# A change to a kernel

A Trainium2 kernel in raw Bass. Each change is traced through the code before it is run; then its result is given, and at the end why.

## The inputs

From the reference program:

~~~python
D_MODEL = 1024
BATCH = 1
SEQ = 512
DEPTH = 1
D_MIX = D_MODEL
HEAD_SIZE = 64
RWKV_DIM = D_MIX // 2
RWKV_HEADS = RWKV_DIM // HEAD_SIZE
POOL_DIM = D_MIX - RWKV_DIM
POOL_WINDOWS = (2, 4, 8, 16)
POOL_GROUPS = len(POOL_WINDOWS)
POOL_GROUP_DIM = POOL_DIM // POOL_GROUPS
DECAY_LORA = max(32, int(round(1.8 * D_MODEL ** 0.5 / 32)) * 32)
AAA_LORA = max(32, int(round(1.8 * D_MODEL ** 0.5 / 32)) * 32)
GATE_LORA = max(32, int(round(0.6 * D_MODEL ** 0.8 / 32)) * 32)
N_DIR = 2
RWKV_IN = 3 * RWKV_DIM + N_DIR * DECAY_LORA + N_DIR * AAA_LORA + GATE_LORA
D_IN = RWKV_IN + POOL_DIM
RWKV_SPLITS = (RWKV_DIM, 2 * RWKV_DIM, 3 * RWKV_DIM,
               3 * RWKV_DIM + N_DIR * DECAY_LORA,
               3 * RWKV_DIM + N_DIR * DECAY_LORA + N_DIR * AAA_LORA)
GN_EPS = 64e-5
RMS_EPS = 1e-5
N_KEYS = 128
N_EXPERTS = N_KEYS * N_KEYS
PEER_HEADS = 8
PEER_TOPK = 16
PEER_QDIM = 256
PEER_KHALF = PEER_QDIM // 2
PEER_BLOCK = 128
CHUNK = 64
N_PREV_CHUNKS = 8
def setup_inputs(seed=0):
    out = dict(first_inputs(seed))
    for name, value in second_inputs(seed + 1).items():
        if name != "x":
            out[name + "_2"] = value
    return out
def setup_inputs(seed=0):
    import zlib
    import numpy as np
    out = dict(_drawn_inputs(seed))
    spreads = {}
    factors = {'k_k': 3.299,
     'ln_x_w': 3.224,
     'ln_x_b': 3.119,
     'n1_g_2': 5.155,
     'n2_g_2': 5.327,
     'rel_bias_2': 4.732,
     'n3_g_2': 7.283,
     'nf_g_2': 2.781}
    for name, (base, spread) in spreads.items():
        noise = np.random.default_rng([zlib.crc32(name.encode()), seed]).standard_normal(out[name].shape)
        drawn = base * np.exp(spread * noise) if base else spread * noise
        out[name] = __import__('jax').numpy.asarray(drawn.astype(out[name].dtype))
    for name, factor in factors.items():
        out[name] = (out[name] * factor).astype(out[name].dtype)
    return out
~~~

## The kernel

This version passes the check below. Parts that the changes do not touch are left out, as marked.

~~~python
import numpy as np
from contextlib import ExitStack
import concourse.bass as bass
from concourse import mybir
F32 = mybir.dt.float32
F32R = mybir.dt.float32r
U32 = mybir.dt.uint32
ALU = mybir.AluOpType
ACT = mybir.ActivationFunctionType
AX = mybir.AxisListType
P = 128
T = 512
TT = T // P
D = 1024
KD = D // P
HEAD = 64
PAIRS = 4
CHUNK = 64
NCHUNK = T // CHUNK
SUB = 16
DECAY = float(np.exp(-0.5))
# ... lines 22 to 42 left out
V_AT, _at = {}, 0
for _name, _n in VECTORS:
    V_AT[_name] = (_at, _n)
    _at += _n
# ... lines 47 to 53 stand in the diff
    C_AT[_name] = (_at, _n)
    _at += _n
N_CONST = _at
class Signals:
# ... lines 58 to 82 left out
def bcast(ap, axis, n):
    dims = [list(x) for x in ap.ap]
    dims.insert(axis, [0, n])
    return bass.AP(ap.tensor, ap.offset, dims)
# ... lines 87 to 93 left out
class Norm:
    def __init__(self, nc, ctx, tag, x, weight, ones, eps, normed=None, sq=None, arrive=(), width=T):
        def sb(name, *dims):
            return ctx.enter_context(nc.sbuf_tensor(f"{tag}_{name}", [P, *dims], F32))
# ... lines 98 to 113 left out
def gemm(nc, tag, w, kt, operands, nblocks, evacuation, norm=None, early=None, following=None, width=T, slots=SLOT):
    with ExitStack() as ctx:
        signal = Signals(nc, ctx)
        raw = ctx.enter_context(nc.sbuf_tensor(f"{tag}_w", [P, slots, kt, P], F32))
        w_hi = ctx.enter_context(nc.sbuf_tensor(f"{tag}_w_hi", [P, slots, kt, P], F32R))
        w_lo = ctx.enter_context(nc.sbuf_tensor(f"{tag}_w_lo", [P, slots, kt, P], F32R))
# ... lines 120 to 124 left out
        ev.out, ev.done, ev.free, ev.own, ev.half = out, signal(f"{tag}_products"), signal(f"{tag}_banks_free"), signal(
            f"{tag}_own"), signal(f"{tag}_half")
        done = ev.done
        size = 2 if kt <= 8 else 6
        ready = early.n if early else 0
# ... lines 130 to 189 left out
        def _(pe):
            def products(i, b, first_turn=False):
# ... lines 192 to 199 left out
                for k in range(kt):
# ... lines 201 to 209 left out
                    high, low = (early.hi[:, k], early.lo[:, k]) if at_hand else (w_hi[:, s, k], w_lo[:, s, k])
# ... lines 211 to 274 left out
        def _(dve):
            def low(n, count):
# ... lines 277 to 338 left out
    def scalar(self, nc, act, i, b):
        pass
# ... lines 341 to 343 left out
    def vector(self, nc, dve, i, b):
        nc.vector.tensor_tensor(self.dst(i * RING + b), self.out[:, b], self.factor, ALU.mult).then_inc(self.free, 1)
# ... lines 346 to 348 left out
    def vector(self, nc, dve, i, b):
        xb = at_block(self.x, i * RING + b)
        nc.vector.scalar_tensor_tensor(out=xb, in0=self.out[:, b], scalar=float(self.scale), in1=xb,
                                       op0=ALU.mult, op1=ALU.add).then_inc(self.free, 1)
class Swiglu(Evacuation):
    def __init__(self, hi, lo, silu, product, scale):
        self.hi, self.lo, self.silu, self.product, self.factor = hi, lo, silu, product, scale
    def scalar(self, nc, act, i, b):
        if b % 2 == 0:
            act.wait_ge(self.free, RING * i + (RING + b + 1))
            silu = self.silu[:, b // 2]
            nc.scalar.activation(silu, silu, ACT.Silu).then_inc(self.half, 1)
    def vector(self, nc, dve, i, b):
        n, j = i * (RING // 2) + b // 2, b // 2
        if b % 2 == 0:
            nc.vector.tensor_tensor(self.silu[:, j], self.out[:, b], self.factor, ALU.mult).then_inc(self.free, 1)
        else:
            product = self.product[:, j]
            dve.wait_ge(self.half, n + 1)
            nc.vector.tensor_tensor(product, self.out[:, b], self.silu[:, j], ALU.mult).then_inc(self.free, 1)
            dve.wait_ge(self.free, RING * i + (RING + b + 1))
            nc.vector.tensor_tensor(product, product, self.factor, ALU.mult).then_inc(self.own, 1)
            dve.wait_ge(self.own, n * 3 + 1)
            hi = at_block(self.hi, n)
            nc.vector.tensor_copy(hi, product).then_inc(self.own, 1)
            dve.wait_ge(self.own, n * 3 + 2)
            nc.vector.tensor_tensor(at_block(self.lo, n), product, hi.bitcast(F32), ALU.subtract).then_inc(self.own, 1)
            dve.wait_ge(self.own, n * 3 + 3)
# ... lines 377 to 379 left out
    def scalar(self, nc, act, i, b):
        if b % 2 == 0:
            n = i * (RING // 2) + b // 2
            for first in (C_GA, C_GB):
                g = at_block(self.pr, n + first)
                ins = nc.scalar.activation(g, g, ACT.Sigmoid)
            ins.then_inc(self.half, 1)
    def vector(self, nc, dve, i, b):
        if b % 2:
            n = i * (RING // 2) + b // 2
            dve.wait_ge(self.half, n + 1)
            ga, gb = at_block(self.pr, n + C_GA), at_block(self.pr, n + C_GB)
            nc.vector.tensor_tensor(ga, self.out[:, b - 1], ga, ALU.mult)
            nc.vector.tensor_tensor(gb, self.out[:, b], gb, ALU.mult).then_inc(self.free, 2)
            dve.wait_ge(self.free, RING * i + (RING + b + 1))
            nc.vector.tensor_tensor(at_block(self.m, n), ga, gb, ALU.add)
def ffn_out_and_norm(nc, w, a_hi, a_lo, x, scale, weight, consts, eps, store, early):
    with ExitStack() as ctx:
        signal = Signals(nc, ctx)
        def sb(name, *shape, dt=F32):
            return ctx.enter_context(nc.sbuf_tensor(name, [P, *shape], dt))
# ... lines 401 to 542 left out
def front(nc, io, x, x_in, const_sb, consts, vec, ar, bk, v, w_end, saved):
    gate_dram, bonus_dram, pool_dram = (s.rearrange("p (a t) -> p a t", a=PAIRS) for s in saved)
    w, weight = io["w_in"], vec("norm1")
    with ExitStack() as ctx:
        signal = Signals(nc, ctx)
        def sb(name, *shape, dt=F32):
            return ctx.enter_context(nc.sbuf_tensor(name, [P, *shape], dt))
        L = T + 2 * PAD
# ... lines 551 to 553 left out
        K, kk, R = sb("k_blocks", PAIRS, T), sb("kk", PAIRS, T), sb("r_blocks", PAIRS, T)
# ... lines 555 to 563 left out
        up, pool_w = v[:, 0:2].rearrange("p a t -> p (a t)").rearrange("p (a n) -> p a n", a=2), v[:, 3].rearrange("p (g n) -> p g n", g=4)
# ... lines 565 to 567 left out
        two = ctx.enter_context(nc.psum_tensor("front_two", [P, 2, T], F32))
# ... lines 569 to 580 left out
        rested, half_shifted, shifted, own = map(signal, ("rested", "half_shifted", "shifted", "front_own"))
        kk_squares, kk_summed, kk_rooted, kk_inverted, kk_spread, kk_made = map(signal, (
            "kk_squares", "kk_summed", "kk_rooted", "kk_inverted", "kk_spread", "kk_made"))
        tanhed, zs, sigs, halves_made, cums, exps, by_pool, operands, kds = map(signal, (
            "tanhed", "lora_products", "lora_sigmoids", "halves_made", "decay_sums", "decay_exps", "operands_by_pool",
            "operands_made", "kd_summed"))
# ... lines 587 to 651 left out
        def _(pe):
# ... lines 653 to 682 left out
                nc.tensor.matmul(bank[rows], consts("heads")[:, 48:80], kk_sq[:, i % 2], start=True, stop=True
                                 ).then_inc(kk_summed, 1)
            def spread_kk():
# ... lines 686 to 690 left out
                for i in range(PAIRS):
                    rows = slice(32 * i, 32 * i + 32)
                    nc.tensor.matmul(za[:, i // 2, i % 2], sel[rows, :], inv[rows, :], start=True, stop=True).then_inc(kk_spread, 1)
            def lora_products(i):
# ... lines 695 to 704 left out
                for d in range(2):
                    rows = slice(HEAD * d, HEAD * d + HEAD)
# ... lines 707 to 858 left out
        def _(dve):
            a = nc.vector
            o = Own(dve, own)
            def low(n):
# ... lines 863 to 909 left out
            def behind(i):
                dve.wait_ge(keys_scaled, 2 * i + 2)
                a.tensor_tensor(K[:, i], bk[:, 0, 1, i], bk[:, 1, 1, i], ALU.add).then_inc(kds, 1)
                for d in range(2):
# ... lines 914 to 918 left out
                    a.tensor_tensor(bk[:, d, 1, i], bk[:, d, 1, i], cum[:, d], ALU.mult).then_inc(operands, 1)
# ... lines 920 to 945 left out
            def bonus(i):
                dve.wait_ge(bonus_sums, i + 1)
                dve.wait_ge(shifted, made(B_V + i))
                a.tensor_tensor(K[:, i], two_bank("bonus", i), v[:, i], ALU.mult).then_inc(bonuses, 1)
# ... lines 950 to 1013 left out
class OutFirst:
    def __init__(self, nc, ctx, w, pool_src):
        def sb(name, *shape, dt=F32):
            return ctx.enter_context(nc.sbuf_tensor(name, [P, *shape], dt))
# ... lines 1018 to 1023 left out
def recurrence(nc, ar, bk, v, w_end, consts, o, line, lines, first):
    with ExitStack() as ctx:
        signal = Signals(nc, ctx)
        def sb(name, *shape):
# ... lines 1028 to 1044 stand in the diff
        pool_in = [signal(f"pool_again_in{j}") for j in range(2)]
# ... lines 1046 to 1061 stand in the diff
            for i in TURNS:
                for name, ahead, chunks in steps:
                    if i + ahead in chunks:
                        n += 1
                        at[name, i + ahead] = n
            return at
        PE_AT, DVE_AT, ACT_AT = counts(PE_STEPS), counts(DVE_STEPS), counts(ACT_STEPS)
        block = ctx.enter_context(nc.Block())
        def inside(c):
            return 0 <= c < NCHUNK
        def token(c, d):
            return c if d == 0 else NCHUNK - 1 - c
        def at(c, d):
# ... lines 1075 to 1082 stand in the diff
        @block.sync
        def _(sp):
            W = line.shape[1]
            sp.dma_start(bass.AP(lines.tensor, 0, [[P * W, 8], [W, P], [1, W]]),
# ... lines 1087 to 1094 left out
        @block.gpsimd
        def _(gp):
            def place_v(c):
# ... lines 1098 to 1108 stand in the diff
                nc.gpsimd.tensor_copy(first.pool_hi[:, j], first.pool[:, j % 2]).then_inc(pool_rounded, 1)
                gp.wait_ge(pool_rounded, j + 1)
                nc.gpsimd.tensor_tensor(first.pool_lo[:, j], first.pool[:, j % 2], first.pool_hi[:, j].bitcast(F32), ALU.subtract
                                        ).then_inc(pool_parted, 1)
                gp.wait_ge(pool_parted, j + 1)
            def split_unit(u):
                gp.wait_ge(units_in[u], 16)
                nc.gpsimd.tensor_copy(first.w_hi[:, u], first.raw[:, u]).then_inc(w_rounded, 1)
                gp.wait_ge(w_rounded, u + 1)
                nc.gpsimd.tensor_tensor(first.w_lo[:, u], first.raw[:, u], first.w_hi[:, u].bitcast(F32), ALU.subtract).then_inc(w_parted, 1)
# ... lines 1119 to 1139 stand in the diff
                if (name, c) in DVE_AT:
                    pe.wait_ge(by_dve[d], DVE_AT[name, c])
            def scalar(name, c, d):
                if (name, c) in ACT_AT:
                    pe.wait_ge(by_act[d], ACT_AT[name, c])
            def product(out, lhs, rhs, start=True, stop=True):
                return nc.tensor.matmul(out, lhs, rhs, start=start, stop=stop)
            tiles = [(p, h, own, halves[1 - h]) for p in range(PAIRS) for h, own in enumerate(halves)]
            for i in TURNS:
                c, n = i + 1, i + 2
                A, D, Q, C = four(i)
# ... lines 1151 to 1257 stand in the diff
                        for p in range(PAIRS):
# ... lines 1259 to 1278 stand in the diff
            def ready(name, c, d):
# ... lines 1280 to 1286 stand in the diff
                        ready("DD", c, d)
                        copy(pair[:, d, :, 0:3:2], C[:, d]).then_inc(by_act[d], 1)
                    if c < TURNED:
                        for d in both:
# ... lines 1291 to 1306 stand in the diff
                        ready("KG", c, d)
                        copy(KG[:, d], Q[:, d, :, 0]).then_inc(by_act[d], 1)
                    for d in both:
                        ready("D8", c, d)
                        copy(pair[:, d, :, 0], C[:, d, :, 0]).then_inc(by_act[d], 1)
# ... lines 1312 to 1317 stand in the diff
                dve.wait_ge(pe_done[d], PE_AT[name, c])
            def made(name, c, d):
                dve.wait_ge(by_dve[d], DVE_AT[name, c])
            def mask(m):
                return bcast(consts(m), 1, PAIRS)
            t = nc.vector.tensor_tensor
# ... lines 1324 to 1339 stand in the diff
                        t(pair[:, d, :, 1], A[:, d, :, 0], RB[:, d, :, 0], ALU.add).then_inc(by_dve[d], 1)
                if inside(i):
# ... lines 1342 to 1347 stand in the diff
                if inside(c):
                    for d in both:
                        ready("R4", c, d)
                        made("R3", c, d)
# ... lines 1352 to 1373 stand in the diff
                        ends = bcast(w_end[:, d, token(i, d), :], 2, HEAD)
                        if i > 0:
                            t(S[c % 2][:, d], Q[:, d, :, 1], S[i % 2][:, d], ALU.add).then_inc(by_dve[d], 1)
                            made("St", i, d)
                            t(S[c % 2][:, d], S[c % 2][:, d], ends, ALU.mult).then_inc(by_dve[d], 1)
                        else:
                            t(S[1][:, d], Q[:, d, :, 1], ends, ALU.mult).then_inc(by_dve[d], 1)
                if inside(i):
                    for d in both:
                        ready("O", i, d)
                        if i > 0:
# ... lines 1385 to 1394 stand in the diff
        def sb(name, *shape, dt=F32):
            return ctx.enter_context(nc.sbuf_tensor(name, [P, *shape], dt))
        c, sq, inv, epst = sb("centred", PAIRS, T), sb("centred_sq", PAIRS, T), sb("head_inverse", T), sb("gn_eps", 1)
# ... lines 1398 to 1410 left out
        unit_of = {unit: u for u, unit in enumerate(OUT_UNITS)}
# ... lines 1412 to 1422 left out
        def _(gp):
            for p in range(PAIRS):
                if p == 0:
                    gp.wait_ge(loaded[0], 16)
                gp.wait_ge(shifted, p + 1)
                nc.gpsimd.tensor_tensor(bonus[:, p], bonus[:, p], gate[:, p], ALU.mult).then_inc(folded, 1)
        @block.tensor
        def _(pe):
            def mean(p):
# ... lines 1432 to 1434 left out
                nc.tensor.matmul(gn[:, p % 2], consts("heads"), o[:, 0, p], start=True, stop=True).then_inc(means, 1)
            def variance(p):
                pe.wait_ge(squares, p + 1)
                pe.wait_ge(centred, PAIRS - 1)
                rows = slice(32 * p, 32 * p + 32)
                nc.tensor.matmul(gn[rows, 0], consts("heads")[:, 48:80], sq[:, p], start=True, stop=True).then_inc(variances, 1)
            def spread_out(p):
# ... lines 1442 to 1445 left out
                rows = slice(32 * p, 32 * p + 32)
                nc.tensor.matmul(gn[:, (p + 1) % 2], sel[rows, :], inv[rows, :], start=True, stop=True).then_inc(spread, 1)
# ... lines 1448 to 1483 left out
        def _(act):
            def high(u):
# ... lines 1486 to 1488 left out
                nc.scalar.copy(w_hi[:, s], raw[:, s]).then_inc(rounded, 1)
# ... lines 1490 to 1492 left out
            def high_y(p):
                act.wait_ge(y_made, p + 1)
                nc.scalar.copy(hi[:, p], c[:, p]).then_inc(y_hi, 1)
# ... lines 1496 to 1515 left out
        def _(dve):
            a = nc.vector
            def low(u):
# ... lines 1519 to 1598 left out
    for at in range(SLOTS):
# ... lines 1600 to 1637 left out
def experts(nc, w, x, weight, keys, consts, uv_tab, norm_after, ffn_in, ffn_out, ffn_weight, next_w, kept):
    with ExitStack() as ctx:
        signal = Signals(nc, ctx)
        def sb(name, *shape, dt=F32):
            return ctx.enter_context(nc.sbuf_tensor(name, [P, *shape], dt))
# ... lines 1643 to 1701 left out
        scored0, copied0, scored, copied, routed, shifted, exped, own = map(signal, (
            "first_scores", "first_copied", "scores_ready", "scores_copied", "tile_routed", "gate_shifted",
            "gate_exped", "route_own"))
# ... lines 1705 to 1730 left out
        def unit_source(j):
            _, table, block, first, count = UNITS1[j]
            rows = (ffn_in, ffn_out)[table][block * P:(block + 1) * P, first * P:(first + count) * P]
# ... lines 1734 to 2474 left out
def mixer_in(nc, w, x, weight, consts, pr, rope_tables, lines, early, following):
    S_USE, T_USE = bank_table()
    s_users = list(S_USE)
    with ExitStack() as ctx:
        signal = Signals(nc, ctx)
        def sb(name, *shape, dt=F32):
            return ctx.enter_context(nc.sbuf_tensor(f"mix_{name}", [P, *shape], dt))
# ... lines 2482 to 2509 left out
        best, masked, toe_made = map(signal, ("index_best", "mask_made", "bias_made"))
# ... lines 2511 to 2545 left out
        def _(pe):
# ... lines 2547 to 2614 left out
            def weigh(u):
# ... lines 2616 to 2621 left out
                for j in range(t + 1):
                    for hh in range(2):
                        rows = slice(HEAD * hh, HEAD * hh + HEAD)
# ... lines 2625 to 2724 left out
        def _(dve):
            a = nc.vector
            def low(n):
# ... lines 2728 to 2859 left out
        signal = Signals(nc, ctx)
# ... lines 2861 to 2869 left out
def ahead_tensors(nc, ctx, tag, n):
    return [ctx.enter_context(nc.sbuf_tensor(f"{tag}_{name}", [P, n, P], dt)) for name, dt in (("w", F32), ("hi", F32R), ("lo", F32R))]
def swiglu_ffn(nc, tag, x, weight, consts, w_in, w_out, early=None, following=None, final=None):
    with ExitStack() as ctx:
        ahead = Ahead(*ahead_tensors(nc, ctx, f"{tag}_ahead", 6), w_out, 6)
        a = parts(nc, ctx, f"{tag}_a", KF)
        with ExitStack() as inner:
            norm = Norm(nc, inner, f"{tag}_norm", x, weight, consts("ones"), RMS_EPS2)
            silu = inner.enter_context(nc.sbuf_tensor(f"{tag}_silu", [P, 2, T], F32))
            product = inner.enter_context(nc.sbuf_tensor(f"{tag}_product", [P, 2, T], F32))
# ... lines 2880 to 2886 left out
def build(nc, io):
# ... lines 2888 to 2890 left out
    lines = nc.dram_tensor("bias_lines", [8 * P, line.shape[1]], F32).ap()
    saved = [nc.dram_tensor(f"{n}_kept", [P, PAIRS * T], F32).ap() for n in ("gate", "bonus", "pool")]
    x_in = io["x"].rearrange("p (k t) -> p k t", k=KD)
    with ExitStack() as whole:
        const_sb = whole.enter_context(nc.sbuf_tensor("const_sb", [P, N_CONST], F32))
        vec_sb = whole.enter_context(nc.sbuf_tensor("vec_sb", [P, N_VEC], F32))
        def consts(name):
            at, n = C_AT[name]
            return const_sb[:, at:at + n]
# ... lines 2900 to 2904 left out
        with ExitStack() as s1:
            ar = s1.enter_context(nc.sbuf_tensor("ar", [P, 2, 2, PAIRS, T], F32))
            with ExitStack() as early:
                bk = early.enter_context(nc.sbuf_tensor("bk", [P, 2, 2, PAIRS, T], F32))
# ... lines 2909 to 2925 left out
        with ExitStack() as s3:
            def sb(name, shape, dt=F32):
                return s3.enter_context(nc.sbuf_tensor(name, shape, dt))
# ... lines 2929 to 2941 left out
def _shape_constants():
    n = np.arange(P)
    head, tok = n // HEAD, n % HEAD
    same = head[:, None] == head[None, :]
    c = np.arange(HEAD)
    near = (tok[:, None] // SUB) == (c[None, :] // SUB)
    low, up = tok[:, None] > c[None, :], tok[:, None] < c[None, :]
    swap = np.zeros((P, P))
# ... lines 2950 to 2953 left out
        elif j < 16:
            swap[i - 8, i] = 1
    parts = {
# ... lines 2957 to 2965 stand in the diff
    }
    consts = np.concatenate([np.asarray(parts[k], np.float32) for k, _ in CONSTS], axis=1)
    t = np.arange(T)
    inv = [1.0 / (np.minimum(t + w // 2, T) - np.maximum(t - w // 2, 0)) for w in WINDOWS]
    edges = np.concatenate([np.concatenate([i[:PAD], i[T - PAD:]]) for i in inv])
    inv_counts = np.broadcast_to(edges.astype(np.float32)[None, :], (P, 4 * 2 * PAD))
    spread = np.zeros((P, P), np.float32)
# ... lines 2973 to 2975 left out
    freq = np.power(np.float32(500000.0), -np.arange(0, 16, 2, dtype=np.float32) / np.float32(16))
    ang = (t.astype(np.float32)[:, None] * freq[None, :]).astype(np.float32)
    cos, sin = np.cos(ang).T, np.sin(ang).T
    table = np.zeros((P, 2, T), np.float32)
    table[:, 0] = 1
    for h in range(2):
        for half, sign in ((0, -1), (1, 1)):
            rows = slice(HEAD * h + 8 * half, HEAD * h + 8 * half + 8)
            table[rows, 0] = cos
            table[rows, 1] = sign * sin
    return consts, np.ascontiguousarray(inv_counts), spread, table.reshape(P, 2 * T)
def _blocks(w):
    k, n = w.shape
    return np.ascontiguousarray(w.reshape(k // P, P, n // P, P).transpose(2, 1, 0, 3).reshape(n, k))
def _channels(a):
    return a.reshape(-1, P).T
def _widen(w, n):
    return np.concatenate([w, np.zeros((w.shape[0], n - w.shape[1]), w.dtype)], axis=1)
def _layout(inp):
    a = {k: np.asarray(v) for k, v in inp.items()}
    one = {k: v[0] for k, v in a.items() if v.ndim > 1}
    consts, inv_counts, spread, rope = _shape_constants()
# ... lines 2998 to 3045 left out
~~~

## The check

Each version is built for the chip and then run in the instruction-level simulator with its race detector on. The run must end, and the outputs must be finite and agree with the reference within bounds. A version can fail by a data race, a semaphore race, a deadlock, NaN or inf, wrong values, a read of memory that it has not written, or a refusal by the build. The simulator fills memory that was never written with NaN and refuses most reads of bytes that still belong to an earlier tile. The race detector takes semaphore waits and drains, with what follows from them, as order. Queue order serves between TensorE's matmuls and transposes, except in the row-tile case below; on another engine it does not order a compute instruction's write after an earlier compute instruction's read, whatever the distance. It also counts as data races, when nothing orders them, two engines on one PSUM bank and 32-partition quadrant, reads included; two matmuls from different row tiles of one tiling mode into one bank and quadrant; and two Pool instructions in which different Q7 cores both read or both write the same 16 partitions, the cores being counted from each operand's start partition. A wait on an engine's compute instruction covers its earlier compute instructions. Most reads of SBUF or PSUM bytes last written under another tensor's name are refused, padding included.

## Change 1, to the kernel above

~~~diff
--- before.py
+++ after.py
@@ -47,7 +47,7 @@
 N_VEC = _at
 CONSTS = [("ident", 128), ("ones", 128), ("heads", 128), ("swap", 128),
           ("low_near", 64), ("low_far", 64), ("up_near", 64), ("up_far", 64),
-          ("heads_up0", 128), ("heads_up1", 128), ("low_incl", 64), ("up_incl", 64), ("eye", 64),
+          ("past0", 128), ("past1", 128), ("eye", 64),
           ("reset", 512), ("slot", 16)]
 C_AT, _at = {}, 0
 for _name, _n in CONSTS:
@@ -1028,17 +1028,18 @@
             return ctx.enter_context(nc.sbuf_tensor(name, [P, 2, *shape, HEAD], F32))
         near, far, pair = sb("near", PAIRS), sb("far", PAIRS), sb("near_pair", PAIRS, 3)
         RB, RF = sb("RB", PAIRS, 2), sb("RF", PAIRS)
-        L, PP = sb("L", 2, PAIRS), [sb(f"PP{n}", 2, PAIRS) for n in range(3)]
+        LB, LP = sb("LB", PAIRS), [sb(f"LP{n}", 2, PAIRS, 2) for n in range(3)]
         X, X1, NT, KG = sb("X", PAIRS), sb("X1", PAIRS, 2), sb("NT", PAIRS), sb("KG", PAIRS)
         S = [sb(f"S{n}", PAIRS) for n in range(2)]
         TB = [sb(f"TB{n}", PAIRS, 2) for n in range(2)]
-        YV = [sb(f"YV{n}", PAIRS, 2) for n in range(2)]
+        YV = sb("YV", PAIRS, 2)
         banks = ctx.enter_context(nc.psum_tensor("rec_banks", [P, 2, 4, PAIRS, 2, HEAD], F32))
         pe_done = [signal(f"rec_products{d}") for d in range(2)]
         by_dve = [signal(f"rec_by_vector{d}") for d in range(2)]
         by_act = [signal(f"rec_by_scalar{d}") for d in range(2)]
         v_placed = [signal(f"rec_v_placed{d}") for d in range(2)]
         identity_added = [signal(f"rec_identity_added{d}") for d in range(2)]
+        masked = [signal(f"rec_masked{d}") for d in range(2)]
         spread = signal("bias_spread")
         pool_rounded, pool_parted, w_rounded, w_parted = map(signal, (
             "pool_again_rounded", "pool_again_parted", "first_units_rounded", "first_units_parted"))
@@ -1046,16 +1047,15 @@
         units_in = [signal(f"first_unit_in{u}") for u in range(OUT_RING)]
         LAST, TURNED = NCHUNK - 1, NCHUNK // 2
         EVERY, AFTER_FIRST, BUT_LAST = range(NCHUNK), range(1, NCHUNK), range(LAST)
-        PE_STEPS = (("DD", 1, EVERY), ("X", 0, AFTER_FIRST), ("V", 1, range(TURNED)), ("E", 1, EVERY), ("B", 1, EVERY), ("D4", 1, EVERY),
-                    ("K", 1, EVERY), ("X1", 0, EVERY), ("R3", 1, EVERY), ("KG", 1, EVERY), ("Y1", 0, EVERY), ("D8", 1, EVERY),
-                    ("Y2", 0, EVERY), ("R4", 1, EVERY), ("Lb", 2, EVERY), ("Y3", 0, EVERY), ("N", 1, EVERY), ("L", 2, EVERY),
-                    ("S", 0, BUT_LAST), ("O", 0, EVERY))
-        DVE_STEPS = (("X", 0, AFTER_FIRST), ("E", 1, EVERY), ("R3", 1, EVERY), ("Y1", 0, EVERY), ("Y2", 0, EVERY), ("R4", 1, EVERY),
-                     ("near", 2, EVERY), ("Y3", 0, EVERY), ("far", 2, EVERY), ("L", 2, EVERY), ("St", 0, range(1, LAST)), ("S", 0, BUT_LAST),
-                     ("O", 0, EVERY),
-                     ("PP", 2, EVERY))
-        ACT_STEPS = (("DD", 1, EVERY), ("V", 1, range(TURNED)), ("D4", 1, EVERY), ("TB", 1, EVERY), ("X1", 0, EVERY), ("KG", 1, EVERY),
-                     ("D8", 1, EVERY), ("N", 1, EVERY))
+        PE_STEPS = (("DD", 1, EVERY), ("V", 1, range(TURNED)), ("E", 1, EVERY), ("X", 0, AFTER_FIRST), ("K", 1, EVERY), ("B", 1, EVERY),
+                    ("D4", 1, EVERY), ("X1", 0, EVERY), ("D1", 0, AFTER_FIRST), ("R3", 1, EVERY), ("KG", 1, EVERY), ("Y1", 0, EVERY),
+                    ("D8", 1, EVERY), ("near", 2, EVERY), ("Y2", 0, EVERY), ("R4", 1, EVERY), ("LB", 2, EVERY), ("Y3", 0, EVERY),
+                    ("N", 1, EVERY), ("LP", 2, EVERY), ("S", 0, BUT_LAST), ("O", 0, EVERY))
+        DVE_STEPS = (("E", 1, EVERY), ("X", 0, AFTER_FIRST), ("R3", 1, EVERY), ("Y1", 0, EVERY), ("near", 2, EVERY), ("Y2", 0, EVERY),
+                     ("R4", 1, EVERY), ("LB", 2, EVERY), ("Y3", 0, EVERY), ("far", 2, EVERY), ("St", 0, range(1, LAST)), ("S", 0, BUT_LAST),
+                     ("O", 0, EVERY))
+        ACT_STEPS = (("DD", 1, EVERY), ("V", 1, range(TURNED)), ("RB", 1, EVERY), ("TB", 1, EVERY), ("D4", 1, EVERY), ("X1", 0, EVERY),
+                     ("KG", 1, EVERY), ("D8", 1, EVERY), ("N", 1, EVERY), ("LP", 2, EVERY))
         TURNS = range(-2, NCHUNK)
         def counts(steps):
             at, n = {}, 0
@@ -1075,8 +1075,8 @@
             return slice(token(c, d) * CHUNK, (token(c, d) + 1) * CHUNK)
         def four(i):
             return [banks[:, :, b] for b in (1, 3, 2 * (i % 2), 2 - 2 * (i % 2))]
-        def head_banks(i, d, plane):
-            return banks[:, d, 1 - i % 2:3 - i % 2, :, plane]
+        def head_bank(i, d, h):
+            return banks[:, d, 1 - i % 2 + h]
         both = (0, 1)
         halves = (slice(0, HEAD), slice(HEAD, P))
         eye = consts("eye")
@@ -1098,11 +1098,11 @@
                 for d in both:
                     turned_by, chunk = (d, c) if c < TURNED else (1 - d, LAST - c)
                     gp.wait_ge(by_act[turned_by], ACT_AT["V", chunk])
-                    if c >= 2:
-                        gp.wait_ge(pe_done[d], PE_AT["O", c - 2])
+                    if c >= 1:
+                        gp.wait_ge(pe_done[d], PE_AT["O", c - 1])
                     for h in both:
                         rows = halves[1 - h]
-                        nc.gpsimd.tensor_copy(YV[c % 2][rows, d, :, h], v[rows, :, at(c, d)]).then_inc(v_placed[d], 1)
+                        nc.gpsimd.tensor_copy(YV[rows, d, :, h], v[rows, :, at(c, d)]).then_inc(v_placed[d], 1)
                         gp.wait_ge(v_placed[d], 2 * c + h + 1)
             def split_pool(j):
                 gp.wait_ge(pool_in[j % 2], 16 * (j // 2 + 1))
@@ -1119,21 +1119,28 @@
                 gp.wait_ge(w_parted, u + 1)
             def add_identity(c):
                 for d in both:
-                    gp.wait_ge(by_dve[d], DVE_AT["L", c])
+                    gp.wait_ge(by_dve[d], DVE_AT["LB", c])
                     if c > 0:
                         gp.wait_ge(by_dve[d], DVE_AT["R4", c - 1])
-                    for h, own in enumerate(halves):
-                        nc.gpsimd.tensor_tensor(pair[own, d, :, 1], L[own, d, h], bcast(consts("eye")[own], 1, PAIRS), ALU.add
-                                                ).then_inc(identity_added[d], 1)
-            add_identity(0)
-            for c in EVERY:
-                if c < LAST:
-                    add_identity(c + 1)
-                place_v(c)
-                if c < PAIRS:
-                    split_pool(c)
-                else:
-                    split_unit(c - PAIRS)
+                    nc.gpsimd.tensor_tensor(pair[:, d, :, 1], LB[:, d], bcast(consts("eye"), 1, PAIRS), ALU.add
+                                            ).then_inc(identity_added[d], 1)
+            def mask_past(c):
+                for d in both:
+                    gp.wait_ge(by_act[d], ACT_AT["LP", c])
+                    past = LP[c % 3][:, d].rearrange("p h a b n -> p (h a) (b n)")
+                    nc.gpsimd.tensor_tensor(past, past, bcast(consts(f"past{d}"), 1, 2 * PAIRS), ALU.mult).then_inc(masked[d], 1)
+            for c in range(NCHUNK + 1):
+                if c < NCHUNK:
+                    add_identity(c)
+                    mask_past(c)
+                if c > 0:
+                    for d in both:
+                        gp.wait_ge(masked[d], min(c + 1, NCHUNK))
+                    place_v(c - 1)
+                    if c <= PAIRS:
+                        split_pool(c - 1)
+                    else:
+                        split_unit(c - 1 - PAIRS)
         @block.tensor
         def _(pe):
             def vector(name, c, d):
@@ -1151,107 +1158,134 @@
                 if inside(c):
                     for d in both:
                         vector("far", c, d)
-                        vector("L", c, d)
+                        vector("LB", c, d)
                         vector("St" if i > 1 else "S", i - 1, d)
                         for p, h, own, _ in tiles:
-                            product(C[own, d, p, 0], L[own, d, h, p], near[own, d, p])
+                            product(C[own, d, p, 0], LB[own, d, p], near[own, d, p])
+                    for d in both:
+                        if c < TURNED:
+                            scalar("LP", c, d)
+                        for p, h, own, other in tiles:
+                            mm = product(C[own, d, p, 1], near[own, d, p], LB[own, d, p])
+                            if c < TURNED:
+                                side = product(Q[other, d, p, 0], v[own, p, at(c, d)], eye[own])
+                        mm.then_inc(pe_done[d], 1)
+                        if c < TURNED:
+                            side.then_inc(pe_done[d], 1)
+                for d in both:
+                    if inside(c):
+                        pe.wait_ge(identity_added[d], c + 1)
+                        scalar("LP", c, d)
+                        scalar("DD", c, d)
+                        scalar("V", c, d)
+                    if inside(i) and i > 0:
+                        vector("S", i - 1, d)
+                        vector("O", i - 1, d)
+                    for p, h, own, other in tiles:
+                        if inside(c):
+                            mm = product(A[own, d, p], pair[own, d, p, 0], pair[own, d, p, 1:3])
+                        if inside(i) and i > 0:
+                            met = product(D[other, d, p, 0], ar[own, d, 0, p, at(i, d)], S[i % 2][own, d, p])
+                        if inside(c):
+                            side = product(Q[other, d, p, h], bk[own, d, 1, p, at(c, d)], eye[own])
+                    if inside(c):
+                        mm.then_inc(pe_done[d], 1)
+                    if inside(i) and i > 0:
+                        met.then_inc(pe_done[d], 1)
+                    if inside(c):
+                        side.then_inc(pe_done[d], 1)
+                if inside(c):
+                    for d in both:
+                        pe.wait_ge(pe_done[d], PE_AT["K", c])
                         for p, h, own, _ in tiles:
-                            mm = product(C[own, d, p, 1], near[own, d, p], L[own, d, h, p])
+                            mm = product(Q[own, d, p, h], bk[own, d, 0, p, at(c, d)], eye[own])
                         mm.then_inc(pe_done[d], 1)
+                for d in both:
+                    if inside(i):
+                        scalar("KG", i, d)
+                        vector("X", i, d)
+                    for p, h, own, other in tiles:
+                        if inside(c):
+                            mm = product(C[own, d, p, 0], pair[own, d, p, 2], pair[own, d, p, 0])
+                        if inside(i):
+                            side = product(D[other, d, p, 0], RF[own, d, p], (X if i else KG)[own, d, p])
+                    if inside(c):
+                        mm.then_inc(pe_done[d], 1)
+                    if inside(i):
+                        side.then_inc(pe_done[d], 1)
                 if inside(i) and i > 0:
                     for d in both:
-                        vector("S", i - 1, d)
-                        vector("O", i - 1, d)
                         for p, h, own, _ in tiles:
-                            mm = product(D[own, d, p, 0], ar[own, d, 0, p, at(i, d)], S[i % 2][own, d, p])
-                        mm.then_inc(pe_done[d], 1)
-                if inside(c):
-                    if c < TURNED:
-                        for d in both:
-                            vector("PP", c, d)
-                            for p, h, own, other in tiles:
-                                mm = product(Q[other, d, p, 0], v[own, p, at(c, d)], eye[own])
-                            mm.then_inc(pe_done[d], 1)
-                    for d in both:
-                        pe.wait_ge(identity_added[d], 2 * c + 2)
-                        vector("PP", c, d)
-                        scalar("DD", c, d)
-                        scalar("V", c, d)
-                        for p, h, own, _ in tiles:
-                            mm = product(A[own, d, p], pair[own, d, p, 0], pair[own, d, p, 1:3])
-                            side = product(Q[own, d, p, h], bk[own, d, 0, p, at(c, d)], eye[own])
-                        mm.then_inc(pe_done[d], 1)
-                        side.then_inc(pe_done[d], 1)
-                    for d in both:
-                        pe.wait_ge(pe_done[d], PE_AT["B", c])
-                        for p, h, own, other in tiles:
-                            mm = product(C[own, d, p, 0], pair[own, d, p, 2], pair[own, d, p, 0])
-                            side = product(Q[other, d, p, h], bk[own, d, 1, p, at(c, d)], eye[own])
-                        mm.then_inc(pe_done[d], 1)
-                        side.then_inc(pe_done[d], 1)
-                if inside(i):
-                    if i > 0:
-                        for d in both:
-                            vector("X", i, d)
-                            for p, h, own, _ in tiles:
-                                product(D[own, d, p, 1], S[i % 2][own, d, p], ar[own, d, 1, p, at(i, d)])
-                    for d in both:
-                        scalar("KG", i, d)
-                        scalar("N", i, d)
-                        for p, h, own, _ in tiles:
-                            mm = product(D[own, d, p, 0], RF[own, d, p], (X if i else KG)[own, d, p])
+                            mm = product(D[own, d, p, 1], S[i % 2][own, d, p], ar[own, d, 1, p, at(i, d)])
                         mm.then_inc(pe_done[d], 1)
                 if inside(c):
                     for d in both:
                         vector("E", c, d)
+                        scalar("RB", c, d)
+                        scalar("D4", c, d)
+                        for p, h, own, _ in tiles:
+                            mm = product(A[own, d, p, 0], near[own, d, p], RB[own, d, p, 0])
+                        mm.then_inc(pe_done[d], 1)
+                    for d in both:
+                        pe.wait_ge(masked[d], c + 1)
                         scalar("TB", c, d)
                         for p, h, own, other in tiles:
-                            mm = product(A[own, d, p, 0], near[own, d, p], RB[own, d, p, 0])
-                            side = product(Q[own, d, p, 0], L[other, d, h, p], v[other, p, at(c, d)])
+                            mm = product(Q[other, d, p, 0], LP[c % 3][other, d, h, p, 0], v[other, p, at(c, d)])
                         mm.then_inc(pe_done[d], 1)
-                        side.then_inc(pe_done[d], 1)
                 if inside(i):
                     for d in both:
                         scalar("X1", i, d)
+                        scalar("N", i, d)
                         for p, h, own, _ in tiles:
                             mm = product(D[own, d, p, 0], NT[own, d, p], X1[own, d, p, 0])
                         mm.then_inc(pe_done[d], 1)
-                if inside(c):
-                    for d in both:
-                        for p, h, own, _ in tiles:
+                for d in both:
+                    if inside(n):
+                        scalar("KG", c, d)
+                    for p, h, own, other in tiles:
+                        if inside(c):
                             mm = product(C[own, d, p, 0], RB[own, d, p, 1], near[own, d, p])
+                        if inside(n):
+                            side = product(Q[other, d, p, 0], ar[own, d, 0, p, at(n, d)], bk[own, d, 0, p, at(n, d)])
+                    if inside(c):
                         mm.then_inc(pe_done[d], 1)
+                    if inside(n):
+                        side.then_inc(pe_done[d], 1)
                 if inside(i):
                     for d in both:
                         vector("Y1", i, d)
                         for p, h, own, _ in tiles:
                             mm = product(D[own, d, p, 0], NT[own, d, p], X[own, d, p])
                         mm.then_inc(pe_done[d], 1)
-                if inside(c):
-                    for d in both:
+                for d in both:
+                    if inside(c):
                         scalar("D8", c, d)
                         vector("R3", c, d)
-                        for p, h, own, _ in tiles:
+                    if inside(n):
+                        vector("near", n, d)
+                    for p, h, own, other in tiles:
+                        if inside(c):
                             mm = product(A[own, d, p, 0], pair[own, d, p, 0], pair[own, d, p, 1])
+                        if inside(n):
+                            side = product(Q[other, d, p, 1], bk[own, d, 0, p, at(n, d)], ar[own, d, 0, p, at(n, d)])
+                    if inside(c):
                         mm.then_inc(pe_done[d], 1)
-                if inside(n):
-                    for d in both:
-                        scalar("KG", c, d)
-                        for p, h, own, _ in tiles:
-                            mm = product(Q[own, d, p, 0], ar[own, d, 0, p, at(n, d)], bk[own, d, 0, p, at(n, d)])
+                    if inside(n):
+                        side.then_inc(pe_done[d], 1)
+                for d in both:
+                    if inside(i):
+                        vector("Y2", i, d)
+                    if inside(c):
+                        vector("R4", c, d)
+                    for p, h, own, other in tiles:
+                        if inside(i):
+                            mm = product(D[own, d, p, 0], NT[own, d, p], X[own, d, p])
+                        if inside(c):
+                            side = product(C[other, d, p, 1], far[own, d, p], RF[own, d, p])
+                    if inside(i):
                         mm.then_inc(pe_done[d], 1)
-                if inside(i):
-                    for d in both:
-                        vector("Y2", i, d)
-                        for p, h, own, _ in tiles:
-                            mm = product(D[own, d, p, 0], NT[own, d, p], X[own, d, p])
-                        mm.then_inc(pe_done[d], 1)
-                if inside(c):
-                    for d in both:
-                        vector("R4", c, d)
-                        for p, h, own, _ in tiles:
-                            mm = product(C[own, d, p, 1], far[own, d, p], RF[own, d, p])
-                        mm.then_inc(pe_done[d], 1)
+                    if inside(c):
+                        side.then_inc(pe_done[d], 1)
                 if inside(n):
                     for d in both:
                         scalar("N", c, d)
@@ -1259,20 +1293,19 @@
                             for b in both:
                                 for h, own in enumerate(halves):
                                     rows = own if b == 0 else halves[1 - h]
-                                    mm = product(banks[rows, d, 1 - i % 2 + h, p], bk[own, d, b, p, at(n, d)], ar[own, d, :, p, at(n, d)])
+                                    mm = product(head_bank(i, d, h)[rows, p], bk[own, d, b, p, at(n, d)], ar[own, d, :, p, at(n, d)])
                         mm.then_inc(pe_done[d], 1)
                 if inside(i):
                     for d in both:
                         vector("Y3", i, d)
                         vector("far", n, d)
-                        scalar("KG", c, d)
                         pe.wait_ge(v_placed[d], 2 * i + 2)
                         if i < LAST:
                             for p, h, own, _ in tiles:
-                                mm = product(Q[own, d, p, 1], TB[i % 2][:, d, p, h], YV[i % 2][:, d, p, h])
+                                mm = product(Q[own, d, p, 1], TB[i % 2][:, d, p, h], YV[:, d, p, h])
                             mm.then_inc(pe_done[d], 1)
                         for p, h, own, _ in tiles:
-                            mm = product(D[own, d, p, 0], YV[i % 2][:, d, p, h], PP[i % 3][:, d, h, p])
+                            mm = product(D[own, d, p, 0], YV[:, d, p, h], LP[i % 3][:, d, h, p, 1])
                         mm.then_inc(pe_done[d], 1)
         @block.scalar
         def _(act):
@@ -1280,7 +1313,7 @@
                 act.wait_ge(pe_done[d], PE_AT[name, c])
             copy = nc.scalar.copy
             for i in TURNS:
-                c = i + 1
+                c, n = i + 1, i + 2
                 A, D, Q, C = four(i)
                 if inside(c):
                     for d in both:
@@ -1291,16 +1324,20 @@
                             ready("V", c, d)
                             copy(v[:, :, at(c, d)], Q[:, d, :, 0]).then_inc(by_act[d], 1)
                     for d in both:
+                        act.wait_ge(by_dve[d], DVE_AT["E", c])
+                        copy(RB[:, d, :, 1], A[:, d, :, 1]).then_inc(by_act[d], 1)
+                    for d in both:
+                        ready("B", c, d)
+                        copy(TB[c % 2][:, d], Q[:, d]).then_inc(by_act[d], 1)
                         ready("D4", c, d)
                         copy(near[:, d], C[:, d, :, 0]).then_inc(by_act[d], 1)
-                        ready("K", c, d)
-                        copy(TB[c % 2][:, d], Q[:, d]).then_inc(by_act[d], 1)
                 if inside(i):
                     for d in both:
-                        ready("X1", i, d)
                         if i > 0:
+                            ready("D1", i, d)
                             copy(X1[:, d], D[:, d]).then_inc(by_act[d], 1)
                         else:
+                            ready("X1", i, d)
                             copy(X1[:, d, :, 0], D[:, d, :, 0]).then_inc(by_act[d], 1)
                 if inside(c):
                     for d in both:
@@ -1312,6 +1349,12 @@
                     for d in both:
                         ready("N", c, d)
                         copy(NT[:, d], C[:, d, :, 1]).then_inc(by_act[d], 1)
+                if inside(n):
+                    for d in both:
+                        ready("LP", n, d)
+                        for h in both:
+                            ins = copy(LP[n % 3][:, d, h], head_bank(i, d, h))
+                        ins.then_inc(by_act[d], 1)
         @block.vector
         def _(dve):
             def ready(name, c, d):
@@ -1324,16 +1367,15 @@
             for i in TURNS:
                 c, n = i + 1, i + 2
                 A, D, Q, C = four(i)
-                if inside(i) and i > 0:
-                    for d in both:
+                for d in both:
+                    if inside(c):
+                        ready("E", c, d)
+                        dve.wait_ge(identity_added[d], c + 1)
+                        t(RB[:, d, :, 0], A[:, d, :, 0], pair[:, d, :, 1], ALU.add).then_inc(by_dve[d], 1)
+                    if inside(i) and i > 0:
                         ready("X", i, d)
                         t(X[:, d], D[:, d, :, 0], KG[:, d], ALU.add).then_inc(by_dve[d], 1)
                 if inside(c):
-                    for d in both:
-                        ready("E", c, d)
-                        dve.wait_ge(identity_added[d], 2 * c + 2)
-                        t(RB[:, d, :, 0], A[:, d, :, 0], pair[:, d, :, 1], ALU.add)
-                        nc.vector.tensor_copy(RB[:, d, :, 1], A[:, d, :, 1]).then_inc(by_dve[d], 1)
                     for d in both:
                         ready("R3", c, d)
                         made("E", c, d)
@@ -1342,6 +1384,11 @@
                     for d in both:
                         ready("Y1", i, d)
                         t(X[:, d], D[:, d, :, 0], X1[:, d, :, 0], ALU.add).then_inc(by_dve[d], 1)
+                if inside(n):
+                    for d in both:
+                        ready("near", n, d)
+                        t(near[:, d], Q[:, d, :, 0], mask("low_near" if d == 0 else "up_near"), ALU.mult).then_inc(by_dve[d], 1)
+                if inside(i):
                     for d in both:
                         ready("Y2", i, d)
                         t(X[:, d], D[:, d, :, 0], X1[:, d, :, 0], ALU.add).then_inc(by_dve[d], 1)
@@ -1352,22 +1399,18 @@
                         t(RF[:, d], A[:, d, :, 0], pair[:, d, :, 1], ALU.add).then_inc(by_dve[d], 1)
                 if inside(n):
                     for d in both:
-                        ready("Lb", n, d)
-                        t(near[:, d], Q[:, d, :, 0], mask("low_near" if d == 0 else "up_near"), ALU.mult).then_inc(by_dve[d], 1)
+                        ready("LB", n, d)
+                        t(LB[:, d], Q[:, d, :, 1], mask("up_near" if d == 0 else "low_near"), ALU.mult).then_inc(by_dve[d], 1)
                 if inside(i):
                     for d in both:
                         ready("Y3", i, d)
-                        t(YV[i % 2][halves[0], d, :, 0], D[halves[0], d, :, 0], X1[halves[0], d, :, 0], ALU.add)
-                        t(YV[i % 2][halves[1], d, :, 1], D[halves[1], d, :, 0], X1[halves[1], d, :, 0], ALU.add).then_inc(by_dve[d], 1)
+                        t(YV[halves[0], d, :, 0], D[halves[0], d, :, 0], X1[halves[0], d, :, 0], ALU.add)
+                        t(YV[halves[1], d, :, 1], D[halves[1], d, :, 0], X1[halves[1], d, :, 0], ALU.add).then_inc(by_dve[d], 1)
                 if inside(n):
                     for d in both:
                         if inside(c):
                             ready("N", c, d)
                         t(far[:, d], Q[:, d, :, 0], mask("low_far" if d == 0 else "up_far"), ALU.mult).then_inc(by_dve[d], 1)
-                    for d in both:
-                        ready("L", n, d)
-                        heads = bcast(consts(f"heads_up{d}").rearrange("p (h n) -> p h n", h=2), 2, PAIRS)
-                        t(L[:, d], head_banks(i, d, 0), heads, ALU.mult).then_inc(by_dve[d], 1)
                 if inside(i) and i < LAST:
                     for d in both:
                         ready("S", i, d)
@@ -1385,10 +1428,6 @@
                             t(o[:, d, :, at(i, d)], D[:, d, :, 0], X1[:, d, :, 1], ALU.add).then_inc(by_dve[d], 1)
                         else:
                             nc.vector.tensor_copy(o[:, d, :, at(i, d)], D[:, d, :, 0]).then_inc(by_dve[d], 1)
-                if inside(n):
-                    for d in both:
-                        incl = bcast(mask("up_incl" if d == 0 else "low_incl"), 1, 2)
-                        t(PP[n % 3][:, d], head_banks(i, d, 1), incl, ALU.mult).then_inc(by_dve[d], 1)
 def mixer_out(nc, o, x, lnw, lnb, consts, saved_in, gate, bonus, sel, first):
     with ExitStack() as ctx:
         signal = Signals(nc, ctx)
@@ -2957,9 +2996,8 @@
         "ident": np.eye(P), "ones": np.ones((P, P)), "heads": same,
         "swap": swap,
         "low_near": low & near, "low_far": low & ~near, "up_near": up & near, "up_far": up & ~near,
-        "heads_up0": np.concatenate([np.where((head == h)[:, None], up & near, up) for h in range(2)], axis=1),
-        "heads_up1": np.concatenate([np.where((head == h)[:, None], low & near, low) for h in range(2)], axis=1),
-        "low_incl": tok[:, None] >= c[None, :], "up_incl": tok[:, None] <= c[None, :],
+        "past0": np.concatenate([up, tok[:, None] <= c[None, :]], axis=1),
+        "past1": np.concatenate([low, tok[:, None] >= c[None, :]], axis=1),
         "eye": tok[:, None] == c[None, :],
         "reset": np.broadcast_to((np.arange(T) % CHUNK != 0)[None, :], (P, T)),
         "slot": np.broadcast_to(np.arange(TOPK)[None, :], (P, TOPK)),
~~~

### Trace

1. Diff in order.
   - Constants: `heads_up*` and `*_incl` go, `past0/1` (128 columns each) come.
   - Buffers: `L` and `PP` become `LB` and `LP` (3 slots, h, pairs, 2 planes). `YV` drops to one slot. `masked` is new.
   - Step tables: PE, DVE and ACT reordered. `D1`, `near`, `LB`, `LP`, `RB` are new.
   - `head_banks` becomes `head_bank(i, d, h)`.
   - Pool: `place_v` waits on `O` of c-1. `add_identity` is one op, and `mask_past` is new.
   - PE: many products now write `[other]` rows, and pairs of steps share one loop.
   - ACT: copies `RB` plane 1 and `LP`. DVE: `near` moves up, `LB` replaces `L`, `PP` goes.

2. Do the tables match issue order, per d?
   - PE issues DD, V, E, X, K, B, D4, X1, D1, R3, KG, Y1, D8, near, Y2, R4, LB, Y3, N, LP, S, O. This equals `PE_STEPS`.
   - DVE issues E, X, R3, Y1, near, Y2, R4, LB, Y3, far, St, S, O: equal.
   - ACT issues DD, V, RB, TB, D4, X1, KG, D8, N, LP: equal.
   - K (bk plane 1) precedes B (plane 0), and TB waits on `ready("B", ...)`, which covers K. The counts close.

3. Space. `LP` is 2*2*4*2*64*4 = 8192 bytes per slot, 24 KiB for three. `PP` was 12 KiB, `L` 4 KiB, `LB` is 2 KiB, and `YV` saves 4 KiB. The constants shrink by 128 columns. Net is near +5.5 KiB, and the total cannot be formed here.

4. Are halves consistent? `near` comes from `Q[other, d, p, 0]` with operands in `own`, so a head's `near`, `LB`, `pair` and `RF` sit in the opposite half.
   - KG writes `Q[other]` from `LP[other]` and `v[other]`, and the turned v of head h lies in `other`, so KG is in the opposite half too. X from `D[other, ...]` matches it.
   - X1 is `product(D[other, d, p, 0], RF[own, d, p], (X if i else KG)[own, d, p])`, which brings the head back.
   - N writes `C[other, d, p, 1]` and brings `NT` back. Y1 then uses `NT[own]` with `X1[own]`, both in the home half.
   - The masks depend on the token only. `LB` uses `up_near` for d=0, as the old `heads_up0` did in its own half. Values look right.

5. Pool. `mask_past(c)` waits for ACT's LP(c). The view is [P, 8, 128] against a mask broadcast 8 times, in SBUF, written in place by each core on its own partitions.
   - For c=0: LP(0) is issued in turn -2, and PE waits `masked[d] >= 1` in turn -1.
   - Middle, c=4: Pool does identity 4, mask 4 (turn 2), then `place_v(3)` after O(2). Turn 3's last products need that, and nothing Pool waits for before it belongs to turn 3.
   - Last, c=8: `masked >= 8`, `place_v(7)` after O(6), then `split_unit(3)`. No cycle shows.

6. Single `YV`: DVE's Y3(i) write waits `ready("Y3", i, d)`, which follows S(i-1) and O(i-1) on PE. Pool's write waits `PE_AT["O", c - 1]`. Both close.

7. Other reuse.
   - `LP[n % 3]` is rewritten after PE's LP(n), which is later than O(n-3).
   - `LB` is rewritten after DVE waited `identity_added[d] >= c + 1` in E.
   - `near(n)` is written after PE's near(n), later than D8(c).
   - ACT's `RB` copy waits for DVE's E, so the two never read bank A together. R3 waits for `RB` before writing A.
   - LB's products wait `vector("near", n, d)`, so DVE's read of Q is over.

8. Which PSUM banks now get two row tiles in one quadrant? Writing `[own]` from `own` puts row tile 0 on partitions 0-63. Writing `[other]` from `own` puts row tile 64 there. Every switch between the forms in one bank needs a wait or an explicit drain, because queue order does not serve across row tiles of one tiling mode there; the Trainium skill's PSUM page says two TensorE writes from different row tiles of one tiling mode into one bank × quadrant raise a collision.
   - K (`Q[other]`) to B (`Q[own]`): `pe.wait_ge(pe_done[d], PE_AT["K", c])` closes it.
   - The previous LP to V or K: `scalar("LP", ...)`; V and K share one form.
   - Q, B to KG to near: KG waits for TB, and near waits for `scalar("KG", c, d)`. Near and LB share one form.
   - C, D8 (`own`) to N (`other`): `vector("R4", c, d)` covers it. DVE's R4 waited for PE's R4, later than D8. Closed.
   - C and A into LP: `scalar("N", c, d)` covers all earlier PE work of direction d.
   - C from last turn's near/LB to the first `C[own, ...]`: `vector("far", c, d)`.

9. Correction to step 8: the wait seen before N's product is `vector("R4", c, d)`, standing beside `vector("Y3", ...)`'s predecessor `vector("Y2", i, d)` on the d loop for Y3. The conclusion for C stands.

10. Bank D. X(i) writes `D[other, d, p, 0]` after `vector("O", i - 1, d)`. X1(i) writes `D[other, d, p, 0]` again, same form, after `vector("X", i, d)`. Next comes D1:
   `if inside(i) and i > 0: for d in both: for p, h, own, _ in tiles: mm = product(D[own, d, p, 1], S[i % 2][own, d, p], ar[own, d, 1, p, at(i, d)])`.
   Is there a wait between X1's last product and this? The printed block has none: the old `vector("S", ...)` and `vector("O", ...)` lines are removed from it, and no `pe_done` wait was added as before B.

11. By hand, i=1, d=0. X1 with h=1 contracts rows 64-127 and writes D (bank 3) partitions 0-63, plane 0. D1 with h=0 contracts rows 0-63 and writes the same bank, partitions 0-63, plane 1. Both are 64-row operands with 64-column outputs, one tiling mode, and the row tiles differ. The only waits PE made since are none for d=0, and `scalar("KG", 1, 1)` and `vector("X", 1, 1)` for d=1. Those were released by KG and X work that precedes X1 of d=0. For d=1 there is no wait at all in between. The planes differ, but the collision goes by bank and quadrant, so disjoint columns do not help.

12. Does another engine order it? ACT's `ready("X1", ...)` is now used only for i=0, and for i>0 ACT waits on D1, later than the pair. Matmuls completing in program order would matter only if queue order counted across row tiles of one tiling mode in one bank and quadrant, and it does not. Turn i=0 has no D1. Turns 1 to 7 all have the pair.
   After D1, Y1's `D[own]` waits `scalar("X1", i, d)`, so that switch is ordered.

13. Forecast: counts, halves, Pool order and buffer reuse close. The switch in bank D from X1's crossed products to D1's straight ones has no wait. It is first met in turn 1 and present on every schedule, so a PSUM conflict between row tiles is expected. The residual doubt is whether the detector sees the pair as far enough apart.

Verdict before the run: it fails with a data race (chance of passing: 14 in 100).

### Result

The version failed with a data race.

~~~text
PsumBankConflict: PSUM bank conflict (core 0): PE WRITE(rec_banks) and the earlier PE WRITE(rec_banks) both use PSUM bank 3, partitions 0-31, and nothing orders them: the earlier instruction is PE instruction #1321 and engine PE is only synchronized with PE instructions through #1289. PSUM collision: two Tensor Engine matmuls from different row tiles (stationary operands at SBUF partitions 64 and 0, tiling mode 64x64) write the same PSUM bank quadrant (partitions 0-63 and 0-63) without ordering. The PE array runs different row tiles of one tiling mode concurrently; on trn2 this is NRT error 1004 (PSUM_COLLISION) at 4 or more fp32 columns per matmul and silently wrong sums at 1-2 columns.
Prior Instruction I-2661 :  PE Matmult out=[dt.float32@rec_banks_set+1920:[[4096, 64], [1, 64]]] in=[dt.float32@X_set+32960:[[512, 64], [1, 64]], dt.float32@RF_set+32960:[[512, 64], [1, 64]]] start_tensor_calc=True stop_tensor_calc=True tile_size=(64, 64) tile_position=(64, 0)  update:S[rec_products0]++1
Current Instruction I-2680 :  PE Matmult out=[dt.float32@rec_banks_set+1600:[[4096, 64], [1, 64]]] in=[dt.float32@ar_set+2112:[[8192, 64], [1, 64]], dt.float32@S1_set:[[512, 64], [1, 64]]] start_tensor_calc=True stop_tensor_calc=True tile_size=(64, 64) tile_position=(0, 0) 
~~~

## Trying a fix

Steps 10 and 11 found it. I-2661 is X1's last d=0 product, row tile 64 (RF_set, X_set); I-2680 is D1's first, row tile 0 (S1_set). Both write bank 3, partitions 0-63. PE is known only through #1289, before #1321. D1 needs a wait on X1's count.

~~~diff
--- before.py
+++ after.py
@@ -1217,4 +1217,6 @@
                     for d in both:
                         for p, h, own, _ in tiles:
+                            if p == 0 and h == 0:
+                                pe.wait_ge(pe_done[d], PE_AT["X1", i])
                             mm = product(D[own, d, p, 1], S[i % 2][own, d, p], ar[own, d, 1, p, at(i, d)])
                         mm.then_inc(pe_done[d], 1)
~~~

Before its first D1 product in each direction, PE waits for the increment on X1's last product, which also covers the earlier ones. That increment is already issued, so no cycle or changed count arises. Y1's switch has scalar("X1", i, d), K to B has its own wait, and KG to near has scalar("KG", c, d). The remaining risk is a different fault hidden behind the stop in turn 1, or a value slip; recounting showed none. Chance of passing: 87 in 100.

The patched version passed the check.

The run confirms that the added wait closes the X1-to-D1 switch in bank D and that no second fault stood behind it in the simulator. The patched version was not run on a chip. The patch cures the fault and keeps every part of the change. It gives up only the overlap between X1's last products and D1's first ones in each direction. No other printed row-tile switch lacks a wait.

## Why change 1 failed

The rule comes from the message and the Trainium skill's PSUM page: two row tiles of one tiling mode may not write one bank and quadrant unordered, disjoint columns included.

Before the change, X, D1 and X1 all wrote D straight, from `own` rows to `own` partitions. Among the 64-row products each quadrant of D kept one row tile, so queue order served.

A chip could be harmed if the two wrote at the same time: the page measured error 1004 at 4 or more columns, and these matmuls have 64. The TensorE page's program-order completion of matmuls does not lift that rule. This pair on a chip: not run.

The trace in hindsight. The trace's forecast was right. Steps 10 and 11 decided it: they name the pair, the bank, the partitions, the row tiles and the turn.

Step 10's words "the old `vector("S", ...)` and `vector("O", ...)` lines are removed from it" hold only for how the diff aligns the new D1 block with the old X block. Those lines guarded the old X products. D1's old products stood under `vector("X", i, d)`, and the new X loop keeps both waits.

Step 1 is false in calling `near` new without limit: the old `DVE_STEPS` had it, and only the PE step is new.

The 5.5 KiB growth recounts correctly. The patched version settles step 3's unformed total and, in the simulator, the other row-tile switches of step 8. Step 8 rests partly on DVE's wait `ready("R4", c, d)`, which is printed in the kernel and left as it is by the change.

To carry over. When a change moves a TensorE product's output or its operands to another partition half, list for each PSUM bank and quadrant the row tile of every successive writer. Require a completion wait, made directly or through another engine, or an explicit drain, wherever the row tile changes within one tiling mode, even if the columns are disjoint.
